# A change to a kernel

A Trainium2 kernel in raw Bass for eight cores. Each change is traced through the code before it is run; then its result is given, and at the end why.

## The inputs

From the reference program:

~~~python
D_MODEL = 2048
BATCH = 16
SEQ = 2048
DEPTH = 2
D_MIX = D_MODEL
GROUP_DIM = 128
N_GROUPS = D_MIX // GROUP_DIM
MLA_WIDTH = D_MIX // 2
V_HEAD_DIM = 128
MLA_HEADS = MLA_WIDTH // V_HEAD_DIM
QK_NOPE_DIM = 128
QK_ROPE_DIM = 64
Q_LORA_RANK = 512
KV_LORA_RANK = 512
ROPE_THETA = 10000.0
Q_BLOCK = 128
CONF_WIDTH = D_MIX // 4
CONF_KERNEL = 31
SC_WIDTH = D_MIX - MLA_WIDTH - CONF_WIDTH
SC_KERNEL = 3
D_FF = 256 * ((8 * D_MODEL // 3 + 255) // 256)
IN_WIDTH = Q_LORA_RANK + KV_LORA_RANK + QK_ROPE_DIM + 2 * CONF_WIDTH + 3 * SC_WIDTH
RMS_EPS = 1e-6
LN_EPS = 1e-5
kernel_name = "hymba_mla_conformer_shortconv_macaron"
def setup_inputs(seed: int = 0) -> dict:
    key = jax.random.key(seed)
    ks = jax.random.split(key, 24)
    f32 = jnp.float32
    L = DEPTH
    def w(k, shape, fan_in):
        return jax.random.normal(k, shape, f32) * (fan_in ** -0.5)
    def gain(k, shape):
        return 1.0 + 0.02 * jax.random.normal(k, shape, f32)
    def small(k, shape):
        return 0.02 * jax.random.normal(k, shape, f32)
    return {
        "x": jax.random.normal(ks[0], (BATCH, SEQ, D_MODEL), f32),
        "ffn1_norm": gain(ks[1], (L, D_MODEL)),
        "ffn1_w_gate": w(ks[2], (L, D_MODEL, D_FF), D_MODEL),
        "ffn1_w_up": w(ks[3], (L, D_MODEL, D_FF), D_MODEL),
        "ffn1_w_down": w(ks[4], (L, D_FF, D_MODEL), D_FF),
        "mix_norm": gain(ks[5], (L, D_MODEL)),
        "w_in": w(ks[6], (L, D_MODEL, IN_WIDTH), D_MODEL),
        "q_norm": gain(ks[7], (L, Q_LORA_RANK)),
        "w_uq": w(ks[8], (L, Q_LORA_RANK, MLA_HEADS * (QK_NOPE_DIM + QK_ROPE_DIM)), Q_LORA_RANK),
        "kv_norm": gain(ks[9], (L, KV_LORA_RANK)),
        "w_ukv": w(ks[10], (L, KV_LORA_RANK, MLA_HEADS * (QK_NOPE_DIM + V_HEAD_DIM)), KV_LORA_RANK),
        "conf_dw_w": w(ks[11], (L, CONF_KERNEL, CONF_WIDTH), CONF_KERNEL),
        "conf_dw_b": small(ks[12], (L, CONF_WIDTH)),
        "conf_ln_g": gain(ks[13], (L, CONF_WIDTH)),
        "conf_ln_b": small(ks[14], (L, CONF_WIDTH)),
        "sc_w": w(ks[15], (L, SC_KERNEL, SC_WIDTH), SC_KERNEL),
        "mix_out_norm": gain(ks[16], (L, N_GROUPS, GROUP_DIM)),
        "w_o": w(ks[17], (L, D_MIX, D_MODEL), D_MIX),
        "ffn2_norm": gain(ks[18], (L, D_MODEL)),
        "ffn2_w_gate": w(ks[19], (L, D_MODEL, D_FF), D_MODEL),
        "ffn2_w_up": w(ks[20], (L, D_MODEL, D_FF), D_MODEL),
        "ffn2_w_down": w(ks[21], (L, D_FF, D_MODEL), D_FF),
        "final_norm": gain(ks[22], (D_MODEL,)),
    }
~~~

## The kernel

This version passes the check below. Parts that the changes do not touch are left out, as marked.

~~~python
import numpy as np
from contextlib import ExitStack
import concourse.bass as bass
import concourse.mybir as mybir
from concourse.bass_utils import run_bass_kernel_spmd
F32 = mybir.dt.float32
BF16 = mybir.dt.bfloat16
ALU = mybir.AluOpType
AF = mybir.ActivationFunctionType
D = 2048
KC = 16
DFF = 5632
FC = 44
NPART = 4
FPP = 11
T = 512
H = 8
NS = 6
NH = 5
NHO = 2
RMS_EPS = 1e-6
LN_EPS = 1e-5
SCALE = float(192 ** -0.5)
NPL = 220
LAG = 6
MM = 0.216
KINDS = {
    'g1': (44, 2048), 'u1': (44, 2048), 'd1': (64, 1408),
# ... lines 29 to 35 stand in the diff
        self.nc = nc
        self.stack = stack
        self.h = dict(pe=nc.tensor, act=nc.scalar, dve=nc.vector, pool=nc.gpsimd, sp=nc.sync)
        self.cnt = {}
        self.sem = {}
        self.semkey = {}
        self.seen = {e: {} for e in self.h}
        self.res = {}
# ... lines 44 to 58 left out
    def _wait(self, eng, stamp):
        sem, key, val, peng = stamp
        if peng == eng:
            if eng == 'pe':
                return
        if val <= 0 or self.seen[eng].get(key, 0) >= val:
            return
        self.h[eng].wait_ge(sem, val)
        self.nwait += 1
        self.seen[eng][key] = val
    def _deps(self, eng, reads, writes):
        need = {}
        def add(stamp):
            k = stamp[1]
            if k not in need or need[k][2] < stamp[2]:
                need[k] = stamp
# ... lines 75 to 85 left out
        for s in need.values():
            self._wait(eng, s)
# ... lines 88 to 98 left out
    def op(self, eng, name, kw, reads=(), writes=()):
# ... lines 100 to 105 left out
    def mm(self, groups, reads=(), writes=()):
        self._deps('pe', reads, writes)
        ins = None
        for out, pairs, start, stop in groups:
            n = len(pairs)
            for i, (l, r) in enumerate(pairs):
                ins = self.nc.tensor.matmul(out, l, r, start=(start and i == 0), stop=(stop and i == n - 1))
                self.ninst += 1
        self.cnt['pe'] += 1
        ins.then_inc(self.sem['pe'], 1)
        self._commit(self._stamp('pe'), 'pe', reads, writes)
    def dma(self, q, out, in_, reads=(), writes=(), semname='d', serialize=True, commit=True):
        ds = self.dsem.get(semname)
        if ds is None:
            ds = [self._newsem(semname), 0]
            self.dsem[semname] = ds
        if serialize and ds[1] > 0:
            self._wait(q, (ds[0], semname, ds[1], 'dma'))
        self._deps(q, reads, writes)
        ins = self.h[q].dma_start(out=out, in_=in_)
        ds[1] += 16
        ins.then_inc(ds[0], 16)
        self.ninst += 1
        stamp = (ds[0], semname, ds[1], 'dma')
        if commit:
            self._commit(stamp, 'dma:' + semname, reads, writes)
        return stamp
    def wait_all_dma(self, eng):
        for name, ds in self.dsem.items():
            if ds[1] > 0:
                self._wait(eng, (ds[0], name, ds[1], 'dma'))
class Step:
    __slots__ = ('loads', 'fn', 'w', 'rel')
    def __init__(self, fn, loads=(), w=0.0, rel=None):
        self.loads = list(loads)
        self.fn = fn
        self.w = w
        self.rel = [x for x in self.loads if x[0] == 'w'] if rel is None else rel
# ... lines 144 to 166 left out
def build(nL, nS, S):
# ... lines 168 to 170 left out
    NV = nS * NT
    NPAR = nL * NPL + 16
    xT = nc.dram_tensor("xT", [NV * KC * 128, T], F32, kind="ExternalInput").ap()
# ... lines 174 to 186 left out
    par_d = nc.dram_tensor("par", [128, NPAR], F32, kind="ExternalInput").ap()
    cst_d = nc.dram_tensor("cst", [128, S], F32, kind="ExternalInput").ap()
    msk_d = nc.dram_tensor("msk", [128, 128], F32, kind="ExternalInput").ap()
    dmat_d = nc.dram_tensor("dmat", [128, 128], F32, kind="ExternalInput").ap()
    with ExitStack() as stack:
# ... lines 192 to 196 left out
        sgt = sb("sgt", [128, 2, T], F32)
        slots = sb("slots", [128, NS, 2048], BF16)
        par = sb("par_sb", [128, NPAR], F32)
        ones = sb("ones", [128, 128], BF16)
        mask = sb("mask", [128, 128], BF16)
        dmat = sb("dmat_sb", [128, 128], F32)
# ... lines 203 to 208 left out
        rsM = sb("rsM", [128, T], F32)
        rsS = sb("rsS", [128, T], F32)
        smb = sb("smb", [128, 4, T], BF16)
        accP = sb("accP", [128, T], F32)
# ... lines 213 to 220 left out
        accL = sb("accL", [128, T], F32)
# ... lines 222 to 230 left out
        ps = stack.enter_context(nc.psum_tensor("ps", [128, 8, 512], F32))
# ... lines 232 to 259 left out
        sch = Sched(nc, stack)
        rot = {}
        def nxt(name, n):
            v = rot.get(name, 0)
            rot[name] = v + 1
            return v % n
        def bankM():
            return nxt('M', 3)
        def bankA():
            return 4 + nxt('A', 4)
        def tmp():
            i = nxt('T', 3)
            return tmpt[:, i, :], ('tmp', i)
        def act(out, in_, func, reads, writes, **kw):
            sch.op('act', 'activation', dict(out=out, in_=in_, func=func, **kw), reads, writes)
        def tt(out, in0, in1, op, reads, writes, eng='dve'):
            sch.op(eng, 'tensor_tensor', dict(out=out, in0=in0, in1=in1, op=op), reads, writes)
        def stt(out, in0, scalar, in1, op0, op1, reads, writes):
            sch.op('dve', 'scalar_tensor_tensor',
                   dict(out=out, in0=in0, scalar=scalar, in1=in1, op0=op0, op1=op1), reads, writes)
        def ts(out, in0, s1, s2, op0, op1, reads, writes):
            kw = dict(out=out, in0=in0, scalar1=s1, scalar2=s2, op0=op0)
            if s2 is not None:
                kw['op1'] = op1
            sch.op('dve', 'tensor_scalar', kw, reads, writes)
        def pc(c):
# ... lines 286 to 291 stand in the diff
        def wload(kind, l, idx):
            nsl, W = KINDS[kind]
# ... lines 294 to 299 stand in the diff
                def wb():
# ... lines 301 to 318 stand in the diff
            sch.dma('pool', out=hin[:, i, :], in_=hd[buf][r0:r0 + 128, :],
                    reads=[('hd', buf, v, kc)], writes=[('hin', i)], semname="hin%d" % i)
            return i
        def hok(buf, v, kc):
            return buf == 'x' or (buf, v, kc) in produced
        def hstore(buf, v, kc, i):
            r0 = (v * KC + kc) * 128
            sch.dma('pool', out=hd[buf][r0:r0 + 128, :], in_=hout[:, i, :],
                    reads=[('hout', i)], writes=[('hd', buf, v, kc)], semname="hout%d" % i)
            produced.add((buf, v, kc))
        def sumsq(src, skey, acc, akey, first):
            sk = skey if isinstance(skey, list) else [skey]
            if first:
                act(acc[:, :], src, AF.Square, sk, [akey])
            else:
                i = nxt('sqt', 2)
                act(sqt[:, i, :], src, AF.Square, sk, [('sqt', i)])
                tt(acc[:, :], acc[:, :], sqt[:, i, :], ALU.add, [akey, ('sqt', i)], [akey])
        def fin1(acc, akey, i):
            act(smb[:, i, :], acc[:, :], AF.Copy, [akey], [('smb', i)])
        def rstd_from(ps_ap, pkey, out_ap, okey, scale, eps):
            act(lnt[:, :], ps_ap, AF.Ln, [pkey], ['lnt'], scale=scale, bias=eps)
            act(out_ap, lnt[:, :], AF.Exp, ['lnt'], [okey], scale=-0.5)
        def fin2(bank, rs, rkey, i):
            sch.mm([(ps[:, bank, :], [(ones[:, :], smb[:, i, :])], True, True)],
                   reads=[('smb', i), 'ones'], writes=[('ps', bank)])
            rstd_from(ps[:, bank, :], ('ps', bank), rs[:, :], rkey, 1.0 / D, RMS_EPS)
        def rs_store(buf, v, rs, rkey):
            sch.dma('pool', out=rsd[buf][v * 128:(v + 1) * 128, :], in_=rs[:, :],
                    reads=[rkey], writes=[('rsd', buf, v)], semname="rst_" + buf)
        def rs_load(buf, v, rs, rkey):
            assert ('rsd', buf, v) in sch.res, (buf, v)
            sch.dma('pool', out=rs[:, :], in_=rsd[buf][v * 128:(v + 1) * 128, :],
                    reads=[('rsd', buf, v)], writes=[rkey], semname="rld_" + str(rkey))
        xkM = [('xnM', kc) for kc in range(KC)]
        xkS = [('xnS', kc) for kc in range(KC)]
        class FFN:
            def __init__(self, which, l, s, t):
                self.which, self.l, self.s, self.t = which, l, s, t
                self.v = s * NT + t
                self.k = ('g1', 'u1', 'd1') if which == 1 else ('g2', 'u2', 'd2')
# ... lines 360 to 367 left out
            def prep(self):
                st = []
                v = self.v
                if self.src == 'x':
                    for kc in range(KC):
                        st.append(Step(lambda i, kc=kc: sumsq(hin[:, i, :], ('hin', i), accP, 'accP', kc == 0),
                                       [('h', 'x', v, kc)]))
                    st.append(Step(lambda: fin1(accP, 'accP', 0)))
                    st.append(Step(lambda: None))
                    st.append(Step(lambda: fin2(bankM(), rsM, 'rsM', 0)))
                else:
                    st.append(Step(lambda: rs_load(self.src, v, rsM, 'rsM')))
                    st.append(Step(lambda: None))
                rs, rk = rsM, 'rsM'
                for kc in range(KC):
                    def f(i, kc=kc):
                        stt(xnM[:, kc, :], hin[:, i, :], pc(self.gcol + kc), rs[:, :], ALU.mult, ALU.mult,
                            [('hin', i), rk, 'par'], [('xnM', kc)])
                    st.append(Step(f, [('h', self.src, v, kc)]))
                return st
            def gu(self):
                st = []
                gk, uk, dk = self.k
                for f in range(FC):
                    box = {}
                    def g(sl, f=f, box=box):
                        b = bankM()
                        box['g'] = b
                        sch.mm([(ps[:, b, :], [(slots[:, sl, kc * 128:(kc + 1) * 128], xnM[:, kc, :])
                                               for kc in range(KC)], True, True)],
                               reads=[('slot', sl)] + xkM, writes=[('ps', b)])
                        gi = f % 2
                        act(sgt[:, gi, :], ps[:, b, :], AF.Tanh, [('ps', b)], [('sg', gi)], scale=0.5)
                        stt(sgt[:, gi, :], sgt[:, gi, :], 1.0, ps[:, b, :], ALU.add, ALU.mult,
                            [('ps', b), ('sg', gi)], [('sg', gi)])
                    def u(sl, f=f, box=box):
                        b = bankM()
                        sch.mm([(ps[:, b, :], [(slots[:, sl, kc * 128:(kc + 1) * 128], xnM[:, kc, :])
                                               for kc in range(KC)], True, True)],
                               reads=[('slot', sl)] + xkM, writes=[('ps', b)])
                        gi = f % 2
                        tt(actb[:, f, :], ps[:, b, :], sgt[:, gi, :], ALU.mult,
                           [('ps', b), ('sg', gi)], [('act', f)])
                    st.append(Step(g, [('w', gk, self.l, f)], 16 * MM))
                    st.append(Step(u, [('w', uk, self.l, f)], 16 * MM))
                return st
            def dn(self):
                st = []
                gk, uk, dk = self.k
                for dc in range(KC):
                    box = {}
                    for q in range(NPART):
                        def d(sl, *hi, dc=dc, q=q, box=box):
# ... lines 421 to 423 left out
                            sch.mm([(ps[:, b, :], [(slots[:, sl, i * 128:(i + 1) * 128], actb[:, q * FPP + i, :])
                                                   for i in range(FPP)], q == 0, q == NPART - 1)],
                                   reads=[('slot', sl)] + [('act', q * FPP + i) for i in range(FPP)],
                                   writes=[('ps', b)])
                            if q == NPART - 1:
                                i = hi[0]
                                if self.final:
                                    ba, bk = big[dc]
                                    stt(ba, ps[:, b, :], 0.25, hin[:, i, :], ALU.mult, ALU.add,
                                        [('ps', b), ('hin', i)], bk)
                                    sumsq(ba, bk, accM, 'accM', dc == 0)
                                    return
                                o = nxt('hout', NHO)
                                stt(hout[:, o, :], ps[:, b, :], 0.25, hin[:, i, :], ALU.mult, ALU.add,
                                    [('ps', b), ('hin', i)], [('hout', o)])
                                sumsq(hout[:, o, :], ('hout', o), accM, 'accM', dc == 0)
                                hstore(self.dst, self.v, dc, o)
                        ld = [('w', dk, self.l, q * 16 + dc)]
                        if q == NPART - 1:
                            ld.append(('h', self.src, self.v, dc))
                        st.append(Step(d, ld, FPP * MM))
                return st
            def post(self):
                st = [Step(lambda: fin1(accM, 'accM', 1))]
                st.append(Step(lambda: None))
                st.append(Step(lambda: fin2(bankM(), rsM, 'rsM', 1)))
                if self.final:
                    fcol = nL * NPL
                    for kc in range(KC):
                        def f(kc=kc):
                            ba, bk = big[kc]
                            stt(ba, ba, pc(fcol + kc), rsM[:, :], ALU.mult, ALU.mult, bk + ['rsM', 'par'], bk)
                            r0 = (self.v * KC + kc) * 128
                            sch.dma('sp', out=outT[r0:r0 + 128, :], in_=ba, reads=bk, semname="fin%d" % (kc % 8))
                        st.append(Step(f))
                elif not self.last:
                    st.append(Step(lambda: rs_store(self.dst, self.v, rsM, 'rsM')))
                else:
                    fcol = nL * NPL
                    for kc in range(KC):
                        def f(i, kc=kc):
                            o = nxt('hout', NHO)
                            stt(hout[:, o, :], hin[:, i, :], pc(fcol + kc), rsM[:, :], ALU.mult, ALU.mult,
                                [('hin', i), 'rsM', 'par'], [('hout', o)])
                            hstore('out', self.v, kc, o)
                        st.append(Step(f, [('h', self.dst, self.v, kc)]))
                return st
        class Joint:
            last = False
# ... lines 473 to 505 stand in the diff
                            def f(kc=kc, z=z, xn=xn, xk=xk):
                                a, k = self.xbuf(z, kc)
                                stt(xn[:, kc, :], a, pc(self.gcol + kc), rsM[:, :], ALU.mult, ALU.mult,
                                    k + ['rsM', 'par'], [(xk, kc)])
                            st.append(Step(f))
                        else:
                            def f(i, kc=kc, xn=xn, xk=xk):
                                stt(xn[:, kc, :], hin[:, i, :], pc(self.gcol + kc), rsM[:, :], ALU.mult, ALU.mult,
                                    [('hin', i), 'rsM', 'par'], [(xk, kc)])
                            st.append(Step(f, [('h', 'x', v, kc)]))
                return st
            def xbuf(self, z, kc):
                if z == 0:
                    return actf[:, kc * T:(kc + 1) * T], [('act', 2 * kc), ('act', 2 * kc + 1)]
                return big[kc]
            def ab(self, z, f):
                if z == 0:
                    return actb[:, f, :], ('act', f)
                return act2[f]
# ... lines 525 to 550 stand in the diff
            def dn(self):
                st = []
                for dc in range(KC):
                    bb = (4 + 2 * (dc % 2), 5 + 2 * (dc % 2))
                    for q in range(NPART):
                        def d(sl, *hi, dc=dc, q=q, bb=bb):
                            for z in range(2):
                                b = bb[z]
                                ks = [self.ab(z, q * FPP + i) for i in range(FPP)]
                                sch.mm([(ps[:, b, :], [(slots[:, sl, i * 128:(i + 1) * 128], ks[i][0])
                                                       for i in range(FPP)], q == 0, q == NPART - 1)],
                                       reads=[('slot', sl)] + [k for _, k in ks], writes=[('ps', b)])
                                if q == NPART - 1:
                                    i = hi[z]
                                    o = nxt('hout', NHO)
                                    stt(hout[:, o, :], ps[:, b, :], 0.25, hin[:, i, :], ALU.mult, ALU.add,
                                        [('ps', b), ('hin', i)], [('hout', o)])
                                    sumsq(hout[:, o, :], ('hout', o), (accM, accS)[z], ('accM', 'accS')[z], dc == 0)
                                    hstore('a', self.v[z], dc, o)
                        ld = [('w', 'd1', self.l, q * 16 + dc)]
                        if q == NPART - 1:
                            ld += [('h', 'x', self.v[0], dc), ('h', 'x', self.v[1], dc)]
                        st.append(Step(d, ld, 2 * FPP * MM))
                return st
            def post(self):
                st = []
                for z in range(2):
                    st.append(Step(lambda z=z: fin1((accM, accS)[z], ('accM', 'accS')[z], 1 + z)))
                for z in range(2):
                    st.append(Step(lambda z=z: fin2(3, rsM, 'rsM', 1 + z)))
                    st.append(Step(lambda z=z: rs_store('a', self.v[z], rsM, 'rsM')))
                return st
        rsG = rsGt[:, :]
        def group_norm_a(src, skey):
            i = nxt('sqb', 3)
            act(sqb[:, i, :], src, AF.Square, [skey], [('sqb', i)])
            return i
        def group_norm_b(i, src, skey, yc, gcol, eps=RMS_EPS):
            sch.mm([(ps[:, 3, :], [(ones[:, :], sqb[:, i, :])], True, True)],
                   reads=[('sqb', i), 'ones'], writes=[('ps', 3)])
            rstd_from(ps[:, 3, :], ('ps', 3), rsG, 'rsG', 1.0 / 128, eps)
            stt(yT[:, yc, :], src, pc(gcol), rsG, ALU.mult, ALU.mult,
                [skey, 'rsG', 'par'], [('xnS', yc)])
        def mix_steps(l, s, t):
# ... lines 595 to 600 left out
            def bg(n):
                for _ in range(min(n, len(bgq))):
                    bgq.pop(0)()
            def add(fn, loads=(), n=0, rel=None):
                if n:
                    def g(*a):
                        fn(*a)
                        bg(n)
                    st.append(Step(g, loads, 0.0, rel))
                else:
                    st.append(Step(fn, loads, 0.0, rel))
            def a0():
                sch.dma('pool', out=cs[:, :], in_=cst_d[:, g0:g0 + T], writes=['cs'], semname='tab')
                rs_load('a', v, rsS, 'rsS')
                if t == 0:
                    sch.op('dve', 'memset', dict(ap=uh[:, :, :], constant=0.0), [], [('uh', j) for j in range(4)])
                    sch.op('dve', 'memset', dict(ap=mh[:, :, :], constant=0.0), [], [('mh', j) for j in range(4)])
            add(a0)
            for k2 in range(KC // 2):
                def f(i0, i1, k2=k2):
                    for i, kc in ((i0, 2 * k2), (i1, 2 * k2 + 1)):
# ... lines 622 to 627 stand in the diff
                         True, True)], reads=[('slot', sl)] + xkS, writes=[('ps', b)])
                return b
            def conv_tap(k, j):
                wcol = base + 56 + j * 31 + k
                if k == 0:
                    ts(cacc[:, j, :], ubuf[:, j, 0:T], pc(wcol), pc(base + 180 + j), ALU.mult, ALU.add,
                       [('ub', j), 'par'], [('cacc', j)])
                else:
                    stt(cacc[:, j, :], ubuf[:, j, k:k + T], pc(wcol), cacc[:, j, :], ALU.mult, ALU.add,
                        [('ub', j), ('cacc', j), 'par'], [('cacc', j)])
            for j in range(4):
# ... lines 639 to 641 left out
                def fg(sl, j=j, box=box):
# ... lines 643 to 645 left out
                    act(ta, ps[:, b, :], AF.Tanh, [('ps', b)], [tk], scale=0.5)
                    sch.op('dve', 'tensor_copy', dict(out=ubuf[:, j, 0:30], in_=uh[:, j, 0:30]), [('uh', j)], [('ub', j)])
                    stt(ubuf[:, j, 30:30 + T], ta, 1.0, ps[:, a, :], ALU.add, ALU.mult,
# ... lines 649 to 654 left out
            def latent(idx0, gcol, dst):
                for j in range(4):
                    def f(sl, j=j):
                        b = win(sl)
                        act(c32[:, j, :], ps[:, b, :], AF.Copy, [('ps', b)], ckeys(j))
                        sumsq(ps[:, b, :], ('ps', b), accL, 'accL', j == 0)
                        if j == 3:
                            fin1(accL, 'accL', 2)
                    add(f, [('w', 'win', l, idx0 + j)], 2)
                def f2():
                    sch.mm([(ps[:, 3, :], [(ones[:, :], smb[:, 2, :])], True, True)],
                           reads=[('smb', 2), 'ones'], writes=[('ps', 3)])
                    rstd_from(ps[:, 3, :], ('ps', 3), rsG, 'rsG', 1.0 / 512, RMS_EPS)
                    for j in range(4):
                        stt(cn[:, dst, j, :], c32[:, j, :], pc(gcol + j), rsG, ALU.mult, ALU.mult,
                            ckeys(j) + ['rsG', 'par'], [('cn', dst, j)])
# ... lines 671 to 673 left out
            def kr1(sl):
                b = win(sl)
                pa, pk = tmp()
                tt(pa, ps[:, b, :], cs[:, :], ALU.mult, [('ps', b), 'cs'], [pk])
# ... lines 678 to 680 left out
            f2k = latent(4, base + 52, 1)
            def kr2():
                pa, pk = box8['p']
                b = bankA()
                sch.mm([(ps[:, b, :], [(dmat[:, :], pa)], True, True)], reads=[pk, 'dmat'], writes=[('ps', b)])
                act(krT[:, g0:g0 + T], ps[:, b, :], AF.Copy, [('ps', b)], [('kr', t)])
            add(kr2, (), 2)
            add(f2k, (), 2)
            for j in range(4):
# ... lines 690 to 695 left out
                def fx(sl, j=j, box=box):
# ... lines 697 to 699 left out
                    tt(mbuf[:, 2:2 + T], ps[:, b, :], ca, ALU.mult, [('ps', b), ck], ['mb'])
# ... lines 701 to 703 left out
                    ts(a2, mbuf[:, 0:T], pc(wc), None, ALU.mult, None, ['mb', 'par'], [a2k])
                    stt(a2, mbuf[:, 1:1 + T], pc(wc + 1), a2, ALU.mult, ALU.add, ['mb', a2k, 'par'], [a2k])
                    stt(a2, mbuf[:, 2:2 + T], pc(wc + 2), a2, ALU.mult, ALU.add, ['mb', a2k, 'par'], [a2k])
                    box['a2'] = (a2, a2k)
                def fb(sl, j=j, box=box):
                    b = win(sl)
                    a2, a2k = box['a2']
                    tt(c32[:, j, :], ps[:, b, :], a2, ALU.mult, [('ps', b), a2k], ckeys(j))
# ... lines 712 to 735 left out
            def proj(h):
                i = h % 2
                r0 = (par2 * H + h) * 128
                box = {}
                def p0(sl):
                    if t > 0:
                        sch.dma('pool', out=Kb[i][:, 0:g0], in_=kscr[r0:r0 + 128, 0:g0],
                                reads=[('kd', par2, h, x) for x in range(t)], writes=kkeys(i, 0, g0),
                                semname="kl%d" % i)
                        sch.dma('pool', out=Vb[i][:, 0:g0], in_=vscr[r0:r0 + 128, 0:g0],
                                reads=[('vd', par2, h, x) for x in range(t)], writes=vkeys(i, 0, g0),
                                semname="vl%d" % i)
# ... lines 748 to 757 left out
                def p2(sl):
# ... lines 759 to 762 left out
                    if t < NT - 1:
                        sch.dma('pool', out=kscr[r0:r0 + 128, g0:g0 + T], in_=Kb[i][:, g0:g0 + T],
                                reads=kkeys(i, g0, g0 + T), writes=[('kd', par2, h, t)], semname="ks%d" % i)
                def p3():
# ... lines 767 to 772 left out
                    if t < NT - 1:
                        sch.dma('pool', out=vscr[r0:r0 + 128, g0:g0 + T], in_=Vb[i][:, g0:g0 + T],
                                reads=vkeys(i, g0, g0 + T), writes=[('vd', par2, h, t)], semname="vs%d" % i)
# ... lines 776 to 819 left out
            def ln_steps():
                mean = accS
                def c0():
# ... lines 823 to 827 left out
                def c1():
                    sch.mm([(ps[:, 3, :], [(ones[:, :], smb[:, 2, :])], True, True)],
                           reads=[('smb', 2), 'ones'], writes=[('ps', 3)])
                    ts(mean[:, :], ps[:, 3, :], 1.0 / 512, None, ALU.mult, None, [('ps', 3)], ['accS'])
                    for j in range(4):
                        sumsq(cacc[:, j, :], ('cacc', j), accL, 'accL', j == 0)
                    fin1(accL, 'accL', 2)
                def c3():
                    sch.mm([(ps[:, 3, :], [(ones[:, :], smb[:, 2, :])], True, True)],
                           reads=[('smb', 2), 'ones'], writes=[('ps', 3)])
                    ta, tk = tmp()
                    tt(ta, mean[:, :], mean[:, :], ALU.mult, ['accS'], [tk])
                    stt(ta, ps[:, 3, :], 1.0 / 512, ta, ALU.mult, ALU.subtract, [('ps', 3), tk], [tk])
                    for j in range(4):
                        tt(cacc[:, j, :], cacc[:, j, :], mean[:, :], ALU.subtract, [('cacc', j), 'accS'], [('cacc', j)])
                    rstd_from(ta, tk, rsG, 'rsG', 1.0, LN_EPS)
                    for j in range(4):
                        tt(cacc[:, j, :], cacc[:, j, :], rsG, ALU.mult, [('cacc', j), 'rsG'], [('cacc', j)])
                add(c0)
# ... lines 847 to 851 left out
                for j in range(4):
                    box = {}
                    def c4(j=j, box=box):
                        ts(cacc[:, j, :], cacc[:, j, :], pc(base + 184 + j), pc(base + 188 + j), ALU.mult, ALU.add,
                           [('cacc', j), 'par'], [('cacc', j)])
                        ta, tk = tmp()
                        act(ta, cacc[:, j, :], AF.Tanh, [('cacc', j)], [tk], scale=0.5)
                        stt(cacc[:, j, :], ta, 1.0, cacc[:, j, :], ALU.add, ALU.mult, [tk, ('cacc', j)], [('cacc', j)])
# ... lines 860 to 867 left out
            for ix in range(len(flat)):
                h, kb = flat[ix]
                if kb == 3 and late:
                    add(late.pop(0), (), 2)
# ... lines 872 to 875 left out
                def fl(ix=ix, h=h, box=box):
                    PV(ix)
                    sch.mm([(ps[:, 3, :], [(ones[:, :], smb[:, 3, :])], True, True)],
                           reads=[('smb', 3), 'ones'], writes=[('ps', 3)])
                    act(lnt[:, :], ps[:, 3, :], AF.Ln, [('ps', 3)], ['lnt'])
                    act(r2e[:, :], lnt[:, :], AF.Exp, ['lnt'], ['r2e'], scale=-1.0)
                    S_(ix + 2)
                    tt(r2e[:, :], ps[:, 6 + h % 2, :], r2e[:, :], ALU.mult, [('ps', 6 + h % 2), 'r2e'], ['r2e'])
# ... lines 884 to 899 left out
            for dc in range(KC):
                def fo(sl, i, dc=dc):
                    b = bankA()
                    sch.mm([(ps[:, b, :], [(slots[:, sl, kc * 128:(kc + 1) * 128], yT[:, kc, :]) for kc in range(KC)],
                             True, True)], reads=[('slot', sl)] + ykeys, writes=[('ps', b)])
                    o = nxt('hout', NHO)
                    tt(hout[:, o, :], ps[:, b, :], hin[:, i, :], ALU.add, [('ps', b), ('hin', i)], [('hout', o)])
                    sumsq(hout[:, o, :], ('hout', o), accS, 'accS', dc == 0)
                    hstore('b', v, dc, o)
                add(fo, [('w', 'wo', l, dc), ('h', 'a', v, dc)])
            add(lambda: fin1(accS, 'accS', 2))
            add(lambda: None)
            add(lambda: fin2(3, rsS, 'rsS', 2))
# ... lines 913 to 921 stand in the diff
        units = [(l, s, t) for l in range(nL) for s in range(nS) for t in range(NT)]
        N = len(units)
        lag = min(LAG, NV - 2)
        npair = 2 if lag >= 4 else 1
        order = [('J', p) for p in range(npair)] + [(1, u) for u in range(2 * npair, lag)]
        for u in range(N):
            if u + lag < N:
                order.append((1, u + lag))
            order.append((2, u))
        ffns = [Joint(0, 2 * u, 2 * u + 1, u == 0) if w == 'J' else FFN(w, *units[u]) for w, u in order]
# ... lines 932 to 938 stand in the diff
            start[order[n]] = len(M)
            gu = F.gu()
            k0 = 2
            M += gu[:k0 - 1]
            M += spread(gu[k0 - 1:], post, 0.0, 0.4 if len(post) > 8 else 0.08)
            dns[order[n]] = len(M)
            dn = F.dn()
            pr = ffns[n + 1].prep() if n + 1 < len(ffns) else []
            M += spread(dn, pr, 0.08, 0.92)
            end[order[n]] = len(M)
# ... lines 949 to 951 left out
        M += post
        for p in range(npair):
            for u in (2 * p, 2 * p + 1):
                start[(1, u)], end[(1, u)] = start[('J', p)], end[('J', p)]
        cum = [0.0]
        for s_ in M:
            cum.append(cum[-1] + s_.w)
        after = [[] for _ in M]
        def at(x):
            return bisect(cum, x)
        def place(steps, a, b):
            n = len(steps)
            for j, s_ in enumerate(steps):
                after[min(len(M) - 1, at(a + (b - a) * (j + 0.5) / n))].append(s_)
        def cast_step(kind, l, i0):
            nsl, W = KINDS[kind]
            n = min(CAST_N, nsl - i0)
            def f():
                sch._wait('pool', pes[max(0, len(pes) - 14)])
                r0 = (l * nsl + i0) * 128
                st_ = sch.dma('pool', out=wdst[kind][r0:r0 + n * 128, :], in_=wsrc[kind][r0:r0 + n * 128, :],
                              semname="cast%d" % nxt('cast', 7), commit=False)
                for i in range(n):
                    wready[(kind, l, i0 + i)] = st_
            return Step(f)
        def casts(kinds, l):
            ls = [[cast_step(k, l, i0) for i0 in range(0, KINDS[k][0], CAST_N)] for k in kinds]
# ... lines 979 to 984 left out
        UW = (2 * FC * KC + NPART * KC * FPP) * MM
        a0 = cum[end[('J', npair - 1)]] + 30.0
        z0 = cum[dns[(2, N - 2)]] - 4.0
        lo = a0
        wst, wnd = {}, {}
        for u in range(N):
            lo = max(lo, cum[end[(1, u)]] + 30.0)
            hi = min(a0 + (z0 - a0) * (u + 1) / N, cum[dns[prv[(2, u)]]] - 4.0)
            wst[u], wnd[u] = lo, hi
            assert hi - lo > 0.4 * UW, (u, lo, hi)
# ... lines 995 to 1002 stand in the diff
                  cum[start[(1, u0)]] - 0.5 * UW)
            place(mixk(l), cum[start[(1, u0)]] - 0.5 * UW, wst[u0] - 0.5 * UW)
            place(f2k(l), cum[start[(1, u0)]], cum[start[(2, u0)]] - 0.5 * UW)
        for u in range(N):
            place(mix_steps(*units[u]), wst[u], wnd[u])
        plan = []
        marks = set(v_ for k_, v_ in enumerate(sorted(set(start.values()))) if k_ % 6 == 0)
        for i, s_ in enumerate(M):
            if i in marks:
                plan.append(Step(sch.new_epoch))
# ... lines 1013 to 1017 left out
                (seqW if x[0] == 'w' else seqH).append(x)
        st8 = dict(w=0, h=0, uw=0, uh=0)
        gotW, gotH = [], []
        pos = {id(x): n for n, x in enumerate(seqW)}
        freed = [False] * len(seqW)
        def pump():
            while st8['h'] < len(seqH) and st8['h'] - st8['uh'] < NH and hok(*seqH[st8['h']][1:]):
                gotH.append(hload(*seqH[st8['h']][1:]))
                st8['h'] += 1
# ... lines 1027 to 1032 stand in the diff
            pes.append(sch._stamp('pe'))
            args = []
            for x in s_.loads:
                if x[0] == 'w':
                    assert iw < len(gotW), x
                    args.append(gotW[iw])
                    iw += 1
                else:
# ... lines 1041 to 1045 left out
            for x in s_.rel:
                freed[pos[id(x)]] = True
            while st8['uw'] < len(seqW) and freed[st8['uw']]:
# ... lines 1049 to 1056 left out
def _slotify_down(W):
    nl = W.shape[0]
    a = W.reshape(nl, NPART, FPP, 128, KC, 128).transpose(0, 1, 4, 3, 2, 5)
# ... lines 1060 to 1064 left out
def prep_shared(inp, nL, S):
# ... lines 1066 to 1084 left out
    NPAR = nL * NPL + 16
    par = np.zeros((128, NPAR), np.float32)
    def colsD(v):
        return v.reshape(KC, 128).T
    for l in range(nL):
        b = l * NPL
        par[:, b:b + 16] = colsD(f('ffn1_norm')[l])
        par[:, b + 16:b + 32] = colsD(f('mix_norm')[l])
        par[:, b + 32:b + 48] = colsD(f('ffn2_norm')[l])
        par[:, b + 48:b + 52] = f('q_norm')[l].reshape(4, 128).T
        par[:, b + 52:b + 56] = f('kv_norm')[l].reshape(4, 128).T
        cw = f('conf_dw_w')[l]
        for j in range(4):
            par[:, b + 56 + j * 31:b + 56 + (j + 1) * 31] = cw[:, j * 128:(j + 1) * 128].T
        par[:, b + 180:b + 184] = f('conf_dw_b')[l].reshape(4, 128).T
        par[:, b + 184:b + 188] = f('conf_ln_g')[l].reshape(4, 128).T
        par[:, b + 188:b + 192] = f('conf_ln_b')[l].reshape(4, 128).T
        sw = f('sc_w')[l]
        for j in range(4):
            par[:, b + 192 + j * 3:b + 192 + (j + 1) * 3] = sw[:, j * 128:(j + 1) * 128].T
        par[:, b + 204:b + 220] = f('mix_out_norm')[l].T
    par[:, nL * NPL:nL * NPL + 16] = colsD(f('final_norm'))
    out['par'] = par
# ... lines 1108 to 1113 left out
    out['dmat'] = ((k[:, None] % 64) == (k[None, :] % 64)).astype(np.float32)
    return out
_CACHE = {}
def run(inputs, nL, n_cores, nS, S, core_ids=None, trace=False):
# ... lines 1118 to 1124 left out
    for c in range(n_cores):
        xs = x[c * nS:(c + 1) * nS]
# ... lines 1127 to 1140 left out
~~~

## The check

Each version is built for the chip and then run in the instruction-level simulator with its race detector on. The run must end, and the outputs must be finite and agree with the reference within bounds. A version can fail by a data race, a semaphore race, a deadlock, NaN or inf, wrong values, a read of memory that it has not written, or a refusal by the build. The simulator fills memory that was never written with NaN and refuses most reads of bytes that still belong to an earlier tile.

## Change 1, to the kernel above

~~~diff
--- before.py
+++ after.py
@@ -29,7 +29,7 @@
     'win': (29, 2048), 'uq': (8, 1024), 'ukv': (8, 1024), 'wo': (16, 2048),
     'g2': (44, 2048), 'u2': (44, 2048), 'd2': (64, 1408),
 }
-CAST_N = 4
+CAST_N = 1
 class Sched:
     ENG = ('pe', 'act', 'dve', 'pool')
     def __init__(self, nc, stack):
@@ -286,6 +286,9 @@
             return par[:, c:c + 1]
         wready = {}
         wbq = []
+        pend = set()
+        gates = {}
+        nload = [0]
         pes = []
         produced = set()
         staged = set()
@@ -294,6 +297,8 @@
             si = nxt('slot', NS)
             r0 = (l * nsl + idx) * 128
             if (kind, l, idx) in staged:
+                if nload[0] in gates:
+                    sch._wait('pool', gates[nload[0]])
                 sch.dma('pool', out=slots[:, si, 0:W], in_=wsrc[kind][r0:r0 + 128, :],
                         writes=[('slot', si)], semname="sslot%d" % si)
                 staged.discard((kind, l, idx))
@@ -301,18 +306,21 @@
                     wready[(kind, l, idx)] = sch.dma(
                         'sp', out=wdst[kind][r0:r0 + 128, :], in_=slots[:, si, 0:W],
                         reads=[('slot', si)], semname="wb%d" % (si % 3))
-                wbq.append(wb)
-                if len(wbq) > 3:
-                    wbq.pop(0)()
+                    pend.discard((kind, l, idx))
+                pend.add((kind, l, idx))
+                wbq.append((nload[0] + 3, wb))
             else:
-                while wbq:
-                    wbq.pop(0)()
+                while (kind, l, idx) in pend:
+                    wbq.pop(0)[1]()
                 sch._wait('sp', wready[(kind, l, idx)])
                 sch.dma('sp', out=slots[:, si, 0:W], in_=wdst[kind][r0:r0 + 128, :],
                         writes=[('slot', si)], semname="slot%d" % si)
+            nload[0] += 1
+            while wbq and wbq[0][0] <= nload[0]:
+                wbq.pop(0)[1]()
             return si
         def wok(kind, l, idx):
-            return (kind, l, idx) in staged or (kind, l, idx) in wready or len(wbq) > 0
+            return (kind, l, idx) in staged or (kind, l, idx) in wready or (kind, l, idx) in pend
         def hload(buf, v, kc):
             i = nxt('hin', NH)
             r0 = (v * KC + kc) * 128
@@ -473,33 +481,35 @@
             def __init__(self, l, va, vb, first):
                 self.l, self.v, self.first = l, (va, vb), first
                 self.gcol = l * NPL
-            def prep(self):
+                self.xs = {}
+            def xload(self, z):
+                v = self.v[z]
+                for kc in range(KC):
+                    r0 = (v * KC + kc) * 128
+                    a, k = self.xbuf(z, kc)
+                    self.xs[z] = sch.dma('sp', out=a, in_=xT[r0:r0 + 128, :], writes=k,
+                                         semname="x%d_%d" % (z, kc % 4), serialize=False)
+            def prep(self, zs=(0, 1)):
                 st = []
                 XN = ((xnM, 'xnM'), (xnS, 'xnS'))
-                for z in range(2):
-                    v = self.v[z]
-                    if self.first:
-                        def ld(z=z, v=v):
-                            for kc in range(KC):
-                                r0 = (v * KC + kc) * 128
-                                a, k = self.xbuf(z, kc)
-                                sch.dma('sp', out=a, in_=xT[r0:r0 + 128, :], writes=k, semname="x%d" % (kc % 8))
-                        st.append(Step(ld))
-                for z in range(2):
+                for z in zs:
                     v = self.v[z]
                     for kc in range(KC):
                         if self.first:
                             def f(kc=kc, z=z):
                                 a, k = self.xbuf(z, kc)
-                                sumsq(a, k, accP, 'accP', kc == 0)
+                                sumsq(a, k, (accP, accL)[z], ('accP', 'accL')[z], kc == 0)
                             st.append(Step(f))
                         else:
                             st.append(Step(lambda i, kc=kc: sumsq(hin[:, i, :], ('hin', i), accP, 'accP', kc == 0),
                                            [('h', 'x', v, kc)]))
-                    st.append(Step(lambda: fin1(accP, 'accP', 0)))
-                    if not self.first:
+                    if self.first:
+                        st.append(Step(lambda z=z: fin1((accP, accL)[z], ('accP', 'accL')[z], 2 * z)))
+                        st.append(Step(lambda z=z: fin2(3, rsM, 'rsM', 2 * z)))
+                    else:
+                        st.append(Step(lambda: fin1(accP, 'accP', 0)))
                         st.append(Step(lambda: None))
-                    st.append(Step(lambda: fin2(3, rsM, 'rsM', 0)))
+                        st.append(Step(lambda: fin2(3, rsM, 'rsM', 0)))
                     xn, xk = XN[z]
                     for kc in range(KC):
                         if self.first:
@@ -525,26 +535,42 @@
             def gu(self):
                 st = []
                 XN = ((xnM, xkM), (xnS, xkS))
-                for f in range(FC):
+                def part(sl, z, f, up, fine):
+                    xn, xk = XN[z]
+                    b = nxt('J', 8)
+                    pairs = [(slots[:, sl, kc * 128:(kc + 1) * 128], xn[:, kc, :]) for kc in range(KC)]
+                    if fine:
+                        for kc in range(KC):
+                            sch.mm([(ps[:, b, :], [pairs[kc]], kc == 0, kc == KC - 1)],
+                                   reads=[('slot', sl), xk[kc]], writes=[('ps', b)])
+                    else:
+                        sch.mm([(ps[:, b, :], pairs, True, True)], reads=[('slot', sl)] + xk, writes=[('ps', b)])
+                    if up:
+                        a, k = self.ab(z, f)
+                        tt(a, ps[:, b, :], sgt[:, z, :], ALU.mult, [('ps', b), ('sg', z)], [k])
+                    else:
+                        act(sgt[:, z, :], ps[:, b, :], AF.Tanh, [('ps', b)], [('sg', z)], scale=0.5)
+                        stt(sgt[:, z, :], sgt[:, z, :], 1.0, ps[:, b, :], ALU.add, ALU.mult,
+                            [('ps', b), ('sg', z)], [('sg', z)])
+                NF = 3 if self.first else 0
+                if self.first:
+                    held = []
+                    lds = [('w', ('g1', 'u1')[j % 2], self.l, j // 2) for j in range(2 * NF)]
+                    for j in range(2 * NF):
+                        def one(sl, j=j):
+                            held.append(sl)
+                            part(sl, 0, j // 2, j % 2, j == 0)
+                        st.append(Step(one, [lds[j]], 16 * MM, rel=[]))
+                    st += self.prep((1,))
+                    for j in range(2 * NF):
+                        st.append(Step(lambda j=j: part(held[j], 1, j // 2, j % 2, j == 0), [], 16 * MM, rel=[lds[j]]))
+                for f in range(NF, FC):
                     def g(sl, f=f):
                         for z in range(2):
-                            xn, xk = XN[z]
-                            b = nxt('J', 8)
-                            sch.mm([(ps[:, b, :], [(slots[:, sl, kc * 128:(kc + 1) * 128], xn[:, kc, :])
-                                                   for kc in range(KC)], True, True)],
-                                   reads=[('slot', sl)] + xk, writes=[('ps', b)])
-                            act(sgt[:, z, :], ps[:, b, :], AF.Tanh, [('ps', b)], [('sg', z)], scale=0.5)
-                            stt(sgt[:, z, :], sgt[:, z, :], 1.0, ps[:, b, :], ALU.add, ALU.mult,
-                                [('ps', b), ('sg', z)], [('sg', z)])
+                            part(sl, z, f, 0, False)
                     def u(sl, f=f):
                         for z in range(2):
-                            xn, xk = XN[z]
-                            b = nxt('J', 8)
-                            sch.mm([(ps[:, b, :], [(slots[:, sl, kc * 128:(kc + 1) * 128], xn[:, kc, :])
-                                                   for kc in range(KC)], True, True)],
-                                   reads=[('slot', sl)] + xk, writes=[('ps', b)])
-                            a, k = self.ab(z, f)
-                            tt(a, ps[:, b, :], sgt[:, z, :], ALU.mult, [('ps', b), ('sg', z)], [k])
+                            part(sl, z, f, 1, False)
                     st.append(Step(g, [('w', 'g1', self.l, f)], 32 * MM))
                     st.append(Step(u, [('w', 'u1', self.l, f)], 32 * MM))
                 return st
@@ -622,6 +648,8 @@
                         stt(xnS[:, kc, :], hin[:, i, :], pc(base + 16 + kc), rsS[:, :], ALU.mult, ALU.mult,
                             [('hin', i), 'rsS', 'par'], [('xnS', kc)])
                 add(f, [('h', 'a', v, 2 * k2), ('h', 'a', v, 2 * k2 + 1)])
+            add(lambda: None)
+            add(lambda: None)
             def win(sl):
                 b = bankA()
                 sch.mm([(ps[:, b, :], [(slots[:, sl, kc * 128:(kc + 1) * 128], xnS[:, kc, :]) for kc in range(KC)],
@@ -913,9 +941,9 @@
             add(lambda: rs_store('b', v, rsS, 'rsS'))
             return st
         sch.op('dve', 'memset', dict(ap=ones[:, :], constant=1.0), [], ['ones'])
-        sch.dma('pool', out=par[:, :], in_=par_d[:, :], writes=['par'], semname='c0')
+        sch.dma('act', out=par[:, :], in_=par_d[:, :], writes=['par'], semname='c0')
         sch.dma('pool', out=mask[:, :], in_=msk_d[:, :], writes=['mask'], semname='c1')
-        sch.dma('pool', out=dmat[:, :], in_=dmat_d[:, :], writes=['dmat'], semname='c2')
+        sch.dma('act', out=dmat[:, :], in_=dmat_d[:, :], writes=['dmat'], semname='c2')
         for l in range(nL):
             c0 = l * NPL + 56
             ts(par[:, c0:c0 + 124], par[:, c0:c0 + 124], 0.5, None, ALU.mult, None, ['par'], ['par'])
@@ -932,7 +960,7 @@
         for k in ('g1', 'u1', 'd1'):
             for idx in range(KINDS[k][0]):
                 staged.add((k, 0, idx))
-        M = list(ffns[0].prep())
+        M = list(ffns[0].prep((0,)))
         start, dns, end, prv = {}, {}, {}, {}
         post = []
         for n, F in enumerate(ffns):
@@ -995,8 +1023,8 @@
             lo = hi
         mixk = lambda l: casts(('win',), l) + casts(('uq', 'ukv'), l) + casts(('wo',), l)
         f2k = lambda l: casts(('g2', 'u2'), l) + casts(('d2',), l)
-        place(mixk(0), 0.2 * a0, 0.6 * a0)
-        place(f2k(0), 0.55 * a0, cum[start[(2, 0)]] - 0.5 * UW)
+        place(mixk(0), 0.5 * a0, 0.85 * a0)
+        place(f2k(0), 0.8 * a0, cum[start[(2, 0)]] - 0.5 * UW)
         for l in range(1, nL):
             u0 = l * NV
             place(casts(('g1', 'u1'), l) + casts(('d1',), l), cum[start[(2, u0 - NV)]] - 0.7 * UW,
@@ -1027,6 +1055,11 @@
             while st8['w'] < len(seqW) and st8['w'] - st8['uw'] < NS and wok(*seqW[st8['w']][1:]):
                 gotW.append(wload(*seqW[st8['w']][1:]))
                 st8['w'] += 1
+        J0 = ffns[0]
+        J0.xload(0)
+        gates[0] = J0.xs[0]
+        J0.xload(1)
+        gates[2] = J0.xs[1]
         iw = ih = 0
         for s_ in plan:
             pump()
~~~

### Trace

1. The hunks, in order:
- `CAST_N` goes from 4 to 1, so each cast DMA moves one slot row block.
- New builder state: `pend`, `gates`, `nload`.
- `wload` gains a gate wait on `pool`. Write-backs are queued with a due index `nload[0] + 3`, and `wok` tests `pend`.
- `Joint` gains `xs` and `xload(z)`. This issues 16 loads on `sp` under names `x{z}_{kc % 4}` with `serialize=False`. `prep(zs)` uses `accP`/`smb 0` for z=0 and `accL`/`smb 2` for z=1 when `first`.
- `Joint.gu` gets `part`. The first unit splits six weight loads into two passes, holding the slots.
- Two empty steps are added to `mix_steps`.
- The `par` and `dmat` loads move to the `act` queue.
- `M` starts with `prep((0,))`, and the layer 0 casts are placed later.
- `xload(0)`, `xload(1)` and gates 0 and 2 are issued before the plan loop.

2. `CAST_N = 1`. `n = min(1, nsl - i0)` is 1, the range steps by 1, and `wready[(kind, l, i0)]` is set for each index. For `wo`, 16 rows give 16 steps. Every index is covered. These DMAs keep the default `serialize=True`, so cast number 8 on `cast0` waits on `pool` for 16 before it is issued. Closed.

3. Is a write-back issued after its slot is reused? Load 0 fills slot 0 and queues (3, wb). `nload` becomes 1, then 2, then 3. At 3 the closure runs, reading `('slot', 0)` on `sp`. Load 6 is the next writer of slot 0, and `writes=[('slot', si)]` then depends on that read. Load 1 is written back at `nload` 4, before load 7. The last staged entries are drained by later loads, or by `while (kind, l, idx) in pend`, which pops from the front and stops once the closure discards the key. A key in `pend` always has an entry in `wbq`, so the pop cannot find an empty list. `wready` is then set before it is read. Closed.

4. Do the held slots deadlock the build? With `NF = 3` there are six loads, g1/u1 for f = 0, 1, 2, and `NS` is 6. `st8['w'] - st8['uw'] < NS` allows exactly these six. All six first-pass steps find `gotW` filled. The next weight, g1 f=3, is needed only after six second-pass steps. Each of those carries `rel=[lds[j]]`, the same tuple object that stands in `loads`, so `pos[id(x)]` resolves. `freed[0]` advances `uw` to 1 after the first, so load 6 goes into slot 0 after part(held[0], 1) has been issued, and its write waits on the PE read. No cycle appears.

5. Does the first pass overwrite x data still needed? z=0 output `actb[:, f]` for f = 0..2 falls on keys `('act', 0..2)`, which hold x chunks 0 and 1 of z=0. `prep((0,))` has already issued every z=0 `stt` that reads them, and the keys order the write. z=1 x data sits in `big[kc]`. The z=1 outputs `act2[f]` come only in the second pass, after `prep((1,))`. Closed; the layout lines of `big` are not printed.

6. PSUM. `part` with `fine` issues 16 single-pair groups with `start` only at kc 0 and `stop` only at kc 15, all into one bank `b`, with no other matmul between them. That is one accumulation group. `fin2(3, ...)` writes bank 3 under key `('ps', 3)`, the same key `nxt('J', 8)` uses, so it waits for the earlier readers. `smb` index 2 is within its 4. Closed.

7. `sch.dma('act', ...)` for `par` and `dmat`: `h['act']` is `nc.scalar`, a queue that can issue DMAs, and source and destination are both F32, so no cast is involved. The following `ts` on `par` reads key `'par'` and waits on c0. Closed.

8. The `sp` x loads. Before, the name was `x%d % (kc % 8)` with `serialize=True`: `if serialize and ds[1] > 0` made `sp` wait for the previous DMA on that semaphore before issuing the next. At most one DMA was in flight per semaphore.

9. After the change, for z=0: kc 0 on `x0_0` gives stamp 16, kc 4 gives 32, kc 8 gives 48, kc 12 gives 64. `serialize=False` drops the wait. `_deps('sp', ...)` sees only writes to fresh keys `('act', 2*kc)` and `('act', 2*kc+1)`, nothing earlier. So `sp` issues kc 0..15 with no wait between them, and four DMAs that all increment `x0_0` are in flight together. z=1 does the same on `x1_0` to `x1_3`.

10. Which value does a consumer wait for? `sumsq(a, k, accP, 'accP', True)` for kc=0 depends on `('act', 0)` and `('act', 1)`, whose stamp is (`x0_0`, 16). ScalarE waits for `x0_0 >= 16`. Does anything make those 16 the increments of the first DMA? The DMA page of the Trainium skill states that each engine posts its own +1, that completion is not FIFO per issuing engine, and that with two DMAs in flight on one semaphore the wait can pass before the earlier one has fully landed, because the later one's early completions fill the count. Here increments of kc 4, 8 and 12 can meet the wait for kc 0. Queue order on `sp` does not close this.

11. Middle and last trips. kc=4 waits for 32, which kc 8 and 12 can help to meet. kc=12 waits for 64, the full total of four DMAs, and is sound. The final `gates` stamp is kc=15 on `x0_3` at 64, also a full total, so the gate itself is sound for that semaphore. The waits at 16, 32 and 48 on each of the four z=0 semaphores are not. Could an earlier full wait cover them? Consumers run kc 0 upward, and nothing before kc=0 on `act` waits for 64. The gate wait is on `pool` only. Not closed.

12. The data consequence would be ScalarE reading part of `actf` chunk 0 before it has landed, but the shape of the fault is an ambiguous wait on a shared semaphore.

13. The other parts close: write-backs, held slots, banks, queues. The one open finding, present from the first x wait, is intermediate-value waits on semaphores with four unserialised DMAs. A semaphore race is the expected first report. Some doubt remains as to whether the detector treats DMAs on one queue as ordered.

Verdict before the run: it fails with a semaphore race (chance of passing: 17 in 100).

### Result

The version failed with a semaphore race.

~~~text
SemaphoreRace: Activation (I-105) waits for semaphore $107 x0_0 >= 16, which can be met by SP (I-51) (incremented it to 16) and also by SP (I-55) (incremented it to 32): on hardware the wait may pass after either.
~~~

## Trying a fix

Step 10 found it. Activation I-105 waits for $107 `x0_0` >= 16; SP I-51 is chunk 0 and SP I-55 chunk 4, both unserialised. Step 10 found it, and each chunk gets its own semaphore: `kc % 4` becomes `kc`, keeping the loads concurrent; no other printed `dma` call passes `serialize=False`.

~~~diff
--- before.py
+++ after.py
@@ -489,5 +489,5 @@
                     a, k = self.xbuf(z, kc)
                     self.xs[z] = sch.dma('sp', out=a, in_=xT[r0:r0 + 128, :], writes=k,
-                                         semname="x%d_%d" % (z, kc % 4), serialize=False)
+                                         semname="x%d_%d" % (z, kc), serialize=False)
             def prep(self, zs=(0, 1)):
                 st = []
~~~

Each of the 32 x loads now has a semaphore that only it raises, once, to 16, so no later load can meet an earlier chunk's wait. The gates wait for chunk 15 alone, which only paces `pool`; readers of a chunk wait through its keys. The patch adds 24 semaphores. The printed names and likely epoch semaphores should still fit. A second fault behind the first, in the held slots or in buffers with left-out layouts, remains possible. Chance of passing: 82 in 100.

The patched version passed the check.

The pass confirms that one semaphore per chunk removes the race and that the 24 added semaphores fit; the total in use rested partly on left-out epoch lines. It cures the fault with the loads still concurrent, though the patched version was not run on a chip. Each gate waited for four chunks at 64 and now waits for chunk 15 only. The held slots and later casts passed along with it, not tested alone.

## Why change 1 failed

The Trainium skill's DMA page gives the deciding rule: up to 16 engines finish separately, and two DMAs in flight on one semaphore can fill each other's count. The old `"x%d" % (kc % 8)` loads shared semaphores too, but the default `serialize=True` protected them. A chip would be exposed too: the page records stale partitions from this pattern (not run for this kernel).

The trace in hindsight. The forecast was right, and for the real cause. Steps 9 and 10 decided it, and they hold. The message settles step 13's doubt "whether the detector treats DMAs on one queue as ordered": both incrementing instructions are on SP and are still reported. The counts in steps 9 and 11 recompute to 16, 32, 48 and 64, with `x0_3` also reaching 64. Step 5 rested on the unprinted layout of `big`; the patched version's pass shows no fault there. Steps 4 and 9 lean partly on left-out lines of the plan loop and of `_deps`.

To carry over. When a change lets DMAs that share a semaphore run without a wait between them, as `serialize=False` does here, list every count a consumer waits for. Such a wait can be met by the increments of a DMA that it did not count, unless that DMA is ordered after the wait or after the increments that the wait counted. Issue from one queue does not give that order.
